# A change to a kernel

A Trainium2 kernel in Tile. Each change is traced through the code before it is run; then its result is given, and at the end why.

## The inputs

From the reference program:

~~~python
D_MODEL = 2048
BATCH = 1
SEQ = 256
DEPTH = 1
SSM_WIDTH = D_MODEL // 2
SSM_GROUP = 16
SSM_GROUPS = SSM_WIDTH // SSM_GROUP
SSM_STATE = 64
ATTN_WIDTH = D_MODEL - SSM_WIDTH
HEAD_DIM = 128
N_HEADS = ATTN_WIDTH // HEAD_DIM
DILATED_BRANCHES = ((128, 1), (512, 4), (2048, 16))
FFN_HIDDEN = ((8 * D_MODEL + 3 * 256 - 1) // (3 * 256)) * 256
IN_PROJ_WIDTH = SSM_WIDTH + 3 * ATTN_WIDTH
N_MOD = 6
DT_MIN = 1e-3
DT_MAX = 1e-1
NORM_EPS = 1e-6
MASK_VALUE = -1e30
DEPTH_2 = 2
GRID_W = 64
CTX_LEN = 256
ROPE_THETA = 10000.0
Q_BLOCK = 128
LN_EPS = 1e-6
RMS_EPS = 1e-6
A_HEADS = 8
A_Q_LORA = 768
A_KV_LORA = 512
A_NOPE = 128
A_ROPE = 64
A_V = 128
A_SCALE = (A_NOPE + A_ROPE) ** -0.5
B_HEADS = 8
B_KV_HEADS = 2
B_GROUP = B_HEADS // B_KV_HEADS
B_HEAD_DIM = 128
B_SCALE = B_HEAD_DIM ** -0.5
A_WIDTH = A_HEADS * A_V
B_WIDTH = B_HEADS * B_HEAD_DIM
ATTN_WIDTH_2 = A_WIDTH + B_WIDTH
C_EXPAND = 2
C_WIDTH = C_EXPAND * D_MODEL
C_GROUPS = 16
N_EVEN = (DEPTH_2 + 1) // 2
def setup_inputs(seed=0):
    out = dict(first_inputs(seed))
    for name, value in second_inputs(seed + 1).items():
        if name != "x":
            out[name + "_2"] = value
    return out
def setup_inputs(seed=0):
    import zlib
    import numpy as np
    out = dict(_drawn_inputs(seed))
    spreads = {}
    factors = {'norm1_w': 8.0,
     'ssm_a_re': 64.0,
     'ssm_a_im': 64.0,
     'ssm_log_dt': 64.0,
     'ssm_b_re': 64.0,
     'ssm_b_im': 64.0,
     'ssm_c_re': 64.0,
     'ssm_c_im': 64.0,
     'q_norm_w': 8.0,
     'k_norm_w': 8.0,
     'norm2_w': 8.0,
     'ctx_2': 8.0,
     'c_ctx_2': 5.682,
     'ada_b_2': 8.0,
     'ln_b_2': 4.135,
     'w_in_attn_2': 3.416,
     'wq_b_2': 8.0,
     'q_lora_norm_2': 8.0,
     'kv_lora_norm_2': 8.0,
     'wkv_b_2': 5.081,
     'q_norm_b_2': 24.734,
     'k_norm_b_2': 26.119,
     'w_out_attn_2': 3.517}
    for name, (base, spread) in spreads.items():
        noise = np.random.default_rng([zlib.crc32(name.encode()), seed]).standard_normal(out[name].shape)
        drawn = base * np.exp(spread * noise) if base else spread * noise
        out[name] = __import__('jax').numpy.asarray(drawn.astype(out[name].dtype))
    for name, factor in factors.items():
        out[name] = (out[name] * factor).astype(out[name].dtype)
    return out
~~~

## The kernel

This version passes the check below. Parts that the changes do not touch are left out, as marked.

~~~python
from contextlib import ExitStack
import concourse.bass as bass
import concourse.tile as tile
from concourse import mybir
from concourse._compat import with_exitstack
F32 = mybir.dt.float32
F32R = mybir.dt.float32r
I32 = mybir.dt.int32
AF = mybir.ActivationFunctionType
ALU = mybir.AluOpType
AX = mybir.AxisListType
PSUM = bass.MemoryType.PSUM
D = 2048
ND = D // 128
HID = 5632
EPS = 1e-6
ALPHA = 2.0 ** 0.5
# ... lines 18 to 24 stand in the diff
        self.hi_t = []
        self.lo_t = []
    def hi(self, k, t):
        return self.hi_t[k // self.per][:, k % self.per, t * 128:(t + 1) * 128]
    def lo(self, k, t):
        return self.lo_t[k // self.per][:, k % self.per, t * 128:(t + 1) * 128]
class Lane:
    def __init__(self, gen):
        self.gen = gen
        self.debt = 0.0
        self.marks = set()
        self.done = False
        self.hold = None
    def _next(self):
        try:
            r = next(self.gen)
        except StopIteration:
            self.done = True
            return
        if isinstance(r, str):
            self.marks.add(r)
        else:
            self.debt -= r
    def advance(self, amount):
        if self.done:
            return
        self.debt += amount
        while self.debt > 0 and not self.done and self.hold not in self.marks:
            self._next()
        self.debt = min(self.debt, 0.0)
# ... lines 55 to 62 left out
def kernel_body(ctx: ExitStack, tc: tile.TileContext, A, out, stop=None, dump=None):
    nc = tc.nc
    V, S, G, PE, SY = nc.vector, nc.scalar, nc.gpsimd, nc.tensor, nc.sync
    const = ctx.enter_context(tc.tile_pool(name="const", bufs=1))
    wp = ctx.enter_context(tc.tile_pool(name="wp", bufs=1))
    sl = ctx.enter_context(tc.tile_pool(name="sl", bufs=1))
    wk = ctx.enter_context(tc.tile_pool(name="wk", bufs=1))
    pp = ctx.enter_context(tc.tile_pool(name="pp", bufs=1, space=PSUM))
    dp = ctx.enter_context(tc.tile_pool(name="dp", bufs=1, space=bass.MemoryType.DRAM))
    NSLAB = 19 - T["raw"]
    NRAW = T["raw"]
    SIDE = T["side"]
# ... lines 75 to 78 left out
    def slab(shape, dt=F32):
        return sl.tile(shape, dt, name=uname("sl"), tag="sl", bufs=NSLAB)
# ... lines 81 to 87 left out
    def ps_mm():
        return pp.tile([128, 512], F32, name=uname("mm"), tag="mm", bufs=4)
    def ps_tp():
        return pp.tile([128, 512], F32, name=uname("tp"), tag="tp", bufs=2)
    def ps_at():
        return pp.tile([128, 512], F32, name=uname("at"), tag="at", bufs=2)
# ... lines 94 to 97 left out
    def mm(o, l, r, start, stop):
        PE.matmul(o, l, r, start=start, stop=stop)
# ... lines 100 to 110 left out
    S.activation(out=condT[:, 0:16], in_=pc0[:, 0:16], func=AF.Silu)
# ... lines 112 to 119 left out
        V.tensor_scalar(out=w, in0=src, scalar1=float(scale), scalar2=EPS, op0=ALU.mult, op1=ALU.add)
        V.tensor_scalar(out=yi, in0=w.bitcast(I32), scalar1=1, scalar2=None, op0=ALU.logical_shift_right)
        V.tensor_scalar(out=yi, in0=yi, scalar1=-1, scalar2=0x5F3759DF, op0=ALU.mult, op1=ALU.add)
        V.tensor_scalar(out=w, in0=w, scalar1=-0.5, scalar2=None, op0=ALU.mult)
# ... lines 124 to 134 left out
    def split(src, hi, lo):
        S.copy(hi, src)
        V.tensor_sub(lo, src, hi.bitcast(F32))
    def transposes(src, n, nt, evac):
        cpb = 512 // (nt * 128)
        for c0 in range(0, n, cpb):
# ... lines 141 to 152 left out
    def raw_tile(src, n):
        raw = wp.tile([128, 2, 512], F32, name=uname("raw"), tag="raw", bufs=NRAW)
        SY.dma_start(raw[:, :, 0:n], src.rearrange("(k p) n -> p k n", p=128))
        return raw
    def full_tile(src, n):
        tag = "wh" if count[0] % 2 else "wl"
        raw = wp.tile([128, 2, 512], F32, name=uname(tag), tag=tag, bufs=3)
        SY.dma_start(raw[:, :, 0:n], src.rearrange("(k p) n -> p k n", p=128))
        return raw
    def wtile(W, r, cols, n, ns=None):
        raw = wp.tile([128, 2, 512], F32, name=uname("raw"), tag="raw", bufs=NRAW)
        o = 0
        for c, m in cols:
            SY.dma_start(raw[:, :, o:o + m], W[r:r + 256, c:c + m].rearrange("(k p) n -> p k n", p=128))
            o += m
        if ns:
            wh, wl = ns([128, 2, 512], F32R), ns([128, 2, 512], F32R)
        else:
            wh = wp.tile([128, 2, 512], F32R, name=uname("wh"), tag="wh", bufs=3)
            wl = wp.tile([128, 2, 512], F32R, name=uname("wl"), tag="wl", bufs=3)
        split(raw[:, :, 0:n], wh[:, :, 0:n], wl[:, :, 0:n])
        return wh, wl
    def gemm_full(act, W, c0, n, nk):
        ps = [ps_mm() for _ in range(2)]
        for k2 in range(0, nk, 2):
            raw = full_tile(W[k2 * 128:(k2 + 2) * 128, c0:c0 + n], n)
            for kk in range(2):
                k = k2 + kk
                for t in range(2):
                    mm(ps[t][:, 0:n], act[k // 4][:, k % 4, t * 128:(t + 1) * 128], raw[:, kk, 0:n],
                       k == 0, k == nk - 1)
            tick()
        return ps
    def gemm(parts, W, r0, nk, c0, n, korder=None, stagger=0, ns=None, lead=0, between=None):
        ps = [ps_mm() for _ in parts]
        cols = c0 if isinstance(c0, list) else [(c0, n)]
        ks = korder or list(range(nk))
        held = []
        def products(k2, wh, wl, a, t, o):
            for k in (k2, k2 + 1):
                mm(o[:, 0:n], a.hi(k, t), wh[:, k % 2, 0:n], k == ks[0], False)
                mm(o[:, 0:n], a.hi(k, t), wl[:, k % 2, 0:n], False, False)
                mm(o[:, 0:n], a.lo(k, t), wh[:, k % 2, 0:n], False, k == ks[-1])
        for i, k2 in enumerate(ks[0::2]):
            extra = nk // 2 - stagger <= i < nk // 2 - 3 or i < lead - 3
            held.append((k2, *wtile(W, r0 + k2 * 128, cols, n, ns if extra else None)))
            if lead - 1 <= i < nk // 2 - stagger or i == nk // 2 - 1:
                for (a, t), o in zip(parts, ps):
                    for h in held:
                        products(*h, a, t, o)
                    if i == lead - 1 and t == 0:
                        between()
                held = []
            tick()
        return ps
    def ada_acc():
        return wp.tile([128, 1024], F32, name=uname("acc"), tag="acc", bufs=2)
    def ada_add(acc, raw, vec, kk, first=False):
        c = condT[:, vec + kk:vec + kk + 1]
        if first:
            V.tensor_scalar(out=acc, in0=raw, scalar1=c, scalar2=None, op0=ALU.mult)
        else:
            V.scalar_tensor_tensor(out=acc, in0=raw, scalar=c, in1=acc, op0=ALU.mult, op1=ALU.add)
    def ada_col(acc, n):
        b = ps_tp()
        for j in range(n):
            mm(b[:, j:j + 1], acc[:, j * 128:(j + 1) * 128], ones[:, 0:1], True, True)
# ... lines 220 to 228 left out
    def ada_gen(W, bc, col0, vecs, accs, row=False):
# ... lines 230 to 234 left out
        for kk in range(ND):
            raw = wp.tile([128, 2, 512], F32, name=uname("raw"), tag="raw", bufs=NRAW)
            rf = raw.rearrange("p k n -> p (k n)")
# ... lines 238 to 248 left out
    def ada_cols(accs, outs, add, mul=None):
        b = ps_tp()
        for j in range(2 * len(accs)):
            mm(b[32 * j:32 * j + 32], e0, accs[j // 2][:, (j % 2) * 512:(j % 2 + 1) * 512], True, True)
        cols = ada_turn(b, 512, 64 * len(accs))
        for i, (d, c0, bc) in enumerate(outs):
# ... lines 255 to 260 left out
    def ada_row(accs, dst):
        b = ps_tp()
        for j in range(4):
            mm(b[32 * j:32 * j + 32], e0, accs[j // 2][:, (j % 2) * 512:(j % 2 + 1) * 512], True, True)
# ... lines 265 to 268 left out
        for h in range(2):
            dst[h] = slab([128, 1024])
            SY.dma_start(dst[h], d[h:h + 1].rearrange("o j n -> o (j n)").to_broadcast([128, 1024]))
    def ada_quad(b, W, r, c0, n, last):
        m = 1024 // n
        raws = []
        for q in range(0, 4, m):
            raw = wp.tile([128, m, n], F32, name=uname("raw"), tag="raw", bufs=NRAW)
            SY.dma_start(raw, W[(r + q) * 128:(r + q + m) * 128, c0:c0 + n].rearrange("(k p) n -> p k n", p=128))
            raws.append(raw)
            yield 1.0
        for j in range(4):
            mm(b[32 * j:32 * j + 32, 0:n], cz[:, r + j], raws[j // m][:, j % m], r == 0, last)
    def ada_pe(W, i, chunks, dst, add, mul=None):
        for c in chunks:
            b = ps_mm()
            for r in range(0, ND, 4):
                yield from ada_quad(b, W, r, i * D + c * 512, 512, r == ND - 4)
            cols = ada_turn(b, 512, 128)
            o = dst[:, c * 4:c * 4 + 4]
            bc = i * ND + c * 4
# ... lines 290 to 293 left out
    def colt():
        return const.tile([128, ND], F32, name=uname("col"))
# ... lines 296 to 301 left out
    def ada_all():
        def cols(W, bc, i, v, dst, add):
            accs = [ada_acc() for _ in range(2)]
            yield from zipped(*(ada_gen(W, bc, i * D + h * 1024, [v], [accs[h]]) for h in range(2)))
            ada_cols(accs, [(dst, 8 * h, bc + i * ND + 8 * h) for h in range(2)], add)
# ... lines 307 to 311 left out
        def half(W, i, dst, add, mul):
            acc = ada_acc()
            yield from ada_gen(W, 0, i * D, [C_C], [acc])
            ada_cols([acc], [(dst, 0, i * ND)], add, mul)
        def cols1(i, dst, add, mul):
            return zipped(half(w_ada, i, dst, add, mul), ada_pe(w_ada, i, (2, 3), dst, add, mul))
# ... lines 318 to 324 left out
        for dsts, i, add in (((shl, shc), 0, 0.0), ((scl, scc), 1, 1.0)):
            for h in range(2):
                accs = [ada_acc() for _ in range(2)]
                yield from ada_gen(aw[0], 96, i * D + h * 1024, [C_C2, C_CC], accs)
                ada_cols(accs, [(d, 8 * h, 96 + i * ND + 8 * h) for d in dsts], add)
# ... lines 330 to 337 left out
    lanes["ada"] = Lane(ada_all())
    rate["ada"] = 0.0
    def add_split(act, src, ns):
        h = ns(src.shape, F32R)
        l = ns(src.shape, F32R)
        split(src, h, l)
        act.hi_t.append(h)
        act.lo_t.append(l)
    def modulated(xn, s_col, sh_col, ns=slab):
        act = Act(4)
        for c in range(0, ND, 4):
            modulate(act, xn, s_col, sh_col, ns, c)
        return act
    def modulated2(xn, s_col, sh_col, ns, dve):
        act = Act(4)
        for _ in range(4):
            act.hi_t.append(ns([128, 4, 256], F32R))
            act.lo_t.append(ns([128, 4, 256], F32R))
        def make(t):
            for g in range(4):
# ... lines 358 to 361 left out
                for c in range(4):
                    k = 4 * g + c
                    c_ = slice(c * 128, (c + 1) * 128)
                    if c >= 4 - dve:
                        V.tensor_scalar(out=f[:, c_], in0=b[:, c_], scalar1=s_col[:, k:k + 1],
                                        scalar2=sh_col[:, k:k + 1], op0=ALU.mult, op1=ALU.add)
                    else:
                        S.activation(out=f[:, c_], in_=b[:, c_], func=AF.Identity,
                                     scale=s_col[:, k:k + 1], bias=sh_col[:, k:k + 1])
                t_ = slice(t * 128, (t + 1) * 128)
                split(f.rearrange("p (c n) -> p c n", c=4), act.hi_t[g][:, :, t_], act.lo_t[g][:, :, t_])
        make(0)
        return act, lambda: make(1)
    def modulate(act, xn, s_col, sh_col, ns, k0):
        cur = {}
        def evac(b, c0, m):
            if c0 == 0:
                cur["f"] = slab([128, 4, 256])
            for c in range(m):
                k = k0 + c0 + c
                S.activation(out=cur["f"][:, c0 + c], in_=b[:, c], func=AF.Identity,
                             scale=s_col[:, k:k + 1], bias=sh_col[:, k:k + 1])
        transposes(lambda c, t: xn(k0 + c, t), 4, 2, evac)
        add_split(act, cur["f"], ns)
    b1 = ExitStack()
    sp = b1.enter_context(tc.tile_pool(name="sp", bufs=1))
    negd = sp.tile([128, 384], F32)
    cnt = sp.tile([128, 384], F32)
    maskb = sp.tile([128, 6], F32)
    cz = sp.tile([128, ND, 32], F32)
    V.memset(cz, 0.0)
    S.copy(cz[:, :, 0], condT[:, 0:16])
    def load_x(src, t, h):
# ... lines 395 to 401 stand in the diff
        s32 = pool32.pop
        are, aim = s32(), s32()
        SY.dma_start(are, A["ssm_a_re"][0].rearrange("(gg g2) n -> gg (g2 n)", g2=2))
        SY.dma_start(aim, A["ssm_a_im"][0].rearrange("(gg g2) n -> gg (g2 n)", g2=2))
        dtl = sp.tile([32, 2], F32, name=uname("dt"))
        SY.dma_start(dtl, A["ssm_log_dt"].rearrange("o (gg g2) -> (o gg) g2", g2=2))
        dt = sp.tile([32, 2], F32, name=uname("dt"))
        S.activation(out=dt, in_=dtl, func=AF.Exp)
        def tt(i0, i1, op, o=None):
            o = s32() if o is None else o
            V.tensor_tensor(out=o, in0=i0, in1=i1, op=op)
            return o
        def ts(i0, a, op0, b=None, op1=None, o=None):
            o = s32() if o is None else o
            if b is None:
                V.tensor_scalar(out=o, in0=i0, scalar1=a, scalar2=None, op0=op0)
            else:
                V.tensor_scalar(out=o, in0=i0, scalar1=a, scalar2=b, op0=op0, op1=op1)
            return o
        mag, ang = s32(), s32()
        for g in range(2):
            c = slice(64 * g, 64 * g + 64)
            V.tensor_scalar(out=mag[:, c], in0=are[:, c], scalar1=dt[:, g:g + 1], scalar2=None, op0=ALU.mult)
            V.tensor_scalar(out=ang[:, c], in0=aim[:, c], scalar1=dt[:, g:g + 1], scalar2=None, op0=ALU.mult)
        S.activation(out=mag, in_=mag, func=AF.Exp)
        trig = []
        BIG = 12582912.0
        for quarter in (0.25, 0.0):
            k = ts(ang, 1.0 / TWO_PI, ALU.mult, quarter, ALU.add)
# ... lines 431 to 440 left out
            trig.append(tt(r, mag, ALU.mult, o=r))
# ... lines 442 to 446 left out
        V.reciprocal(out=den, in_=den)
# ... lines 448 to 472 left out
        V.tensor_scalar(out=co[:, 1, 0], in0=co[:, 0, 1], scalar1=-1.0, scalar2=None, op0=ALU.mult)
# ... lines 474 to 476 left out
        def products(half):
            gs = slice(16 * half, 16 * half + 16)
            prt = [slab([128, 4, 256]) for _ in range(2)]
            pr = [prt[j // 4][:, j % 4] for j in range(8)]
            prs.append(pr)
            bre, bim = bb[:, half, 0], bb[:, half, 1]
# ... lines 483 to 497 left out
        def expand(half):
            ex = sp.tile([128, 2, 16, 128], F32, name=uname("ssm_h"), tag="ssm_h")
            for comp in range(2):
                e = ex[:, comp].rearrange("p k (j g c) -> p k j g c", j=4, g=2)
                for j in range(4):
                    for g in range(2):
                        S.activation(out=e[:, :, j, g], in_=prs[half][2 * j + comp].rearrange("p (g c) -> p g c", c=16),
                                     func=AF.Copy, scale=maskb[:, g:g + 1])
                yield 0.5
            ct = slab([128, 2, 4, 128])
            for comp in range(2):
                cx = w2([128, 4, 2, 64], "wb")
                for g in range(2):
                    S.activation(out=cx[:, :, g], in_=cn[:, comp, 4 * half:4 * half + 4], func=AF.Copy,
                                 scale=maskb[:, 2 + 2 * comp + g:3 + 2 * comp + g])
                b = ps_tp()
                for kk in range(4):
                    PE.transpose(b[:, kk * 128:(kk + 1) * 128], cx[:, kk].rearrange("p g n -> p (g n)"), ident)
# ... lines 516 to 518 left out
            V.tensor_tensor(out=cc[:, :, 16 * half:16 * half + 16], in0=c_[:, :, :, 0], in1=c_[:, :, :, 1], op=ALU.add)
            bt = sp.tile([128, 2, 16, 128], F32, name=uname("ssm_b"), tag="ssm_b", bufs=2)
            bls.append(bt)
# ... lines 522 to 529 left out
            for kk in range(4):
                for comp in range(2):
                    for i in range(4):
                        mm(b[32 * i:32 * i + 32, kk * 128:(kk + 1) * 128], ct[:, comp, kk, 32 * i:32 * i + 32],
# ... lines 534 to 543 left out
            V.tensor_tensor(out=dg, in0=ident[0:32, 0:32].unsqueeze(1).to_broadcast(shape),
                            in1=d32[:, half].rearrange("p k i -> p (k i)").unsqueeze(2).to_broadcast(shape), op=ALU.mult)
# ... lines 546 to 555 left out
            l2s.append(l2)
        def inputs(half, us, h):
            for comp in range(2):
                for q in range(2):
                    b = ps_at()
                    for g in range(8):
                        mm(b[:, g * 64:(g + 1) * 64], bls[half][:, comp, 8 * q + g], us[:, 8 * q + g], True, True)
                    copy = S.copy if q else V.tensor_copy
                    copy(h[:, comp, 16 * half + 8 * q:16 * half + 8 * q + 8, 1:65], b.rearrange("p (g n) -> p g n", n=64))
# ... lines 565 to 575 left out
        def powers():
# ... lines 577 to 580 left out
            for r in range(4):
                nxt = slab([128, 2, 32, 16])
# ... lines 583 to 589 left out
                cur = nxt
                for half in range(2):
                    o = l1[half].rearrange("p q k (r g c) -> p q k r g c", r=4, g=2)
                    for g in range(2):
                        S.activation(out=o[:, :, :, r, g], in_=cur[:, :, 16 * half:16 * half + 16], func=AF.Copy,
                                     scale=maskb[:, g:g + 1])
            l1s.extend(l1)
        def outputs(half, us, h):
            for ip in range(2):
                b = ps_at()
                for il in range(2):
                    for k in range(4):
                        g = 4 * k + 2 * ip + il
                        o = b[:, (il * 4 + k) * 64:(il * 4 + k + 1) * 64]
                        mm(o, l2s[half][:, g].rearrange("p r c -> p (r c)"), us[:, g], True, False)
                        for comp in range(2):
                            mm(o, l1s[half][:, comp, g], h[:, comp, 16 * half + g, 0:64], False, comp == 1)
                for il in range(2):
                    i = 2 * ip + il
                    for r in range(4):
                        copy = V.tensor_copy if r % 2 else S.copy
                        copy(uT[half][32 * i:32 * i + 32, :, r:256:4],
                             b[32 * r:32 * r + 32, il * 256:(il + 1) * 256].rearrange("p (k n) -> p k n", n=64))
                yield 1.0
        d32 = sp.tile([32, 2, 4, 4], F32, name="ssm_d")
        for i in range(4):
            V.tensor_copy(d32[:, :, :, i], colv[32 * i:32 * i + 32, C_D:C_D + 8].rearrange("p (h k) -> p h k", h=2))
        cc = slab([128, 2, 32, 16])
        l1s = []
        for half in range(2):
# ... lines 620 to 638 stand in the diff
    def ada_tiles(g, i, dst):
        k0, k1 = groups[g]
        n = 128 * (k1 - k0)
        m = 1024 // n
        acc = (w2([128, 512]) if i else ada_acc())[:, 0:n]
        c0 = i * D + k0 * 128
        for r in range(0, ND, m):
            raw = wp.tile([128, m, n], F32, name=uname("raw"), tag="raw", bufs=NRAW)
            SY.dma_start(raw, w_ada[r * 128:(r + m) * 128, c0:c0 + n].rearrange("(k p) n -> p k n", p=128))
            for kk in range(m):
                ada_add(acc, raw[:, kk], C_C, r + kk, r + kk == 0)
            yield
        b = ada_col(acc, k1 - k0)
        o = dst[:, k0:k1]
        V.tensor_tensor(out=o, in0=b[:, 0:k1 - k0], in1=bcol[:, i * ND + k0:i * ND + k1], op=ALU.add)
        if i == 1:
            V.scalar_tensor_tensor(out=o, in0=o, scalar=1.0, in1=colv[:, C_N1 + k0:C_N1 + k1],
                                   op0=ALU.add, op1=ALU.mult)
# ... lines 657 to 669 stand in the diff
            for n in range(2):
                h_products(ups[n], k2, n, 0, ND - 1)
                yield
    def qkv_tiles(n, g0, g1, bank):
        k0, k1 = groups[g0][0], groups[g1 - 1][1]
        o = [bank() for _ in range(2)]
        for k2 in range(k0, k1, 2):
            h_products(o, k2, n + 2, k0, k1 - 1)
            yield
        if g0 == 0:
            qkv[n] = slab([128, 2, 512])
        for t in range(2):
            d = qkv[n][:, t]
            if g0 == 0:
                S.copy(d, o[t])
            else:
                V.tensor_tensor(out=d, in0=o[t], in1=d, op=ALU.add)
    def in_tiles(g):
        yield from u_tiles(g)
        for n in SIDE[g]:
            yield from qkv_tiles(n, g, g + 1, ps_at)
    def turns(*gens):
        first, others = gens[0], list(gens[1:])
        for _ in first:
            for g in others:
                next(g, None)
            tick()
        for g in others:
            for _ in g:
                tick()
    xT = []
    xs = [[load_x(A["x"], t, h) for h in range(2)] for t in range(2)]
    first = zipped(ada_tiles(0, 0, sh1), ada_tiles(0, 1, sc1))
    ss = small([128, 2, 4], "ssx")
    for t in range(2):
        for h in range(2):
            for q in range(2):
                junk = junk_tile()
                S.activation(out=junk, in_=xs[t][h][:, q * 512:(q + 1) * 512], func=AF.Square,
                             accum_out=ss[:, t, 2 * h + q:2 * h + q + 1])
    s1 = small([128, 2], "s1")
    V.tensor_reduce(out=s1, in_=ss, axis=AX.X, op=ALU.add)
    r = rsqrt(s1, 1.0 / D, [128, 2])
    next(first)
    next(first)
    rd = w2([128, 2, 128], "wc")
    for t in range(2):
        S.activation(out=rd[:, t], in_=ident, func=AF.Copy, scale=r[:, t:t + 1])
    for c0 in range(0, ND, 2):
        b = ps_tp()
        for c in range(2):
            for t in range(2):
                o = (c * 2 + t) * 128
                k = c0 + c
                mm(b[:, o:o + 128], xs[t][k // 8][:, (k % 8) * 128:(k % 8 + 1) * 128], rd[:, t], True, True)
        if c0 % 4 == 0:
            xT.append(slab([128, 4, 256]))
        S.copy(xT[-1][:, c0 % 4:c0 % 4 + 2], b.rearrange("p (c n) -> p c n", c=2))
    for _ in first:
        pass
    bb = slab([128, 2, 2, 256])
    cn = slab([128, 2, 8, 64])
    def params():
# ... lines 733 to 745 left out
            yield
        SY.dma_start(rows[0:96, 128:256], A["ada_b_2"].rearrange("o (r p) -> (o r) p", p=128))
        yield
        pcol = ps_tp()
        PE.transpose(pcol[:, 0:128], rows[:, 0:128], ident)
        PE.transpose(pcol[:, 128:256], rows[:, 128:256], ident)
        S.copy(colv[:, C_N2:NCOL], pcol[:, C_N2:NCOL])
        S.copy(bcol[:, 96:192], pcol[:, 128:224])
        S.activation(out=condT[:, 16:48], in_=pcol[:, 16:48], func=AF.Silu)
        S.mul(qsc, pcol[:, C_QN:C_QN + 1], float(128.0 ** -0.5))
        SY.dma_start(maskb, A["k_mask"])
        for i, n in enumerate(("re", "im")):
            for half in range(2):
                SY.dma_start(bb[:, half, i].rearrange("p (g c) -> p g c", c=16),
                             A["ssm_b_" + n][0, 32 * half:32 * half + 32].rearrange("(gg g2) n c -> (g2 n) gg c", g2=2))
            SY.dma_start(cn[:, i], A["ssm_c_" + n][0].rearrange("(kk g) c n -> (g c) kk n", g=8))
            yield
        SY.dma_start(negd, A["k_negd"])
        SY.dma_start(cnt, A["k_cnt"])
    lanes["ssm"] = Lane(ssm())
    rate["ssm"] = 0.0
    lanes["ssm"].hold = "prep"
    ups = [[ps_mm() for _ in range(2)] for _ in range(2)]
    qkv = [None] * 6
    turns(ada_group(1), in_tiles(0), params())
    rate["ssm"] = T["ssm0"]
    rate["ada"] = T["ada0"]
    for g in range(2, len(groups)):
        turns(ada_group(g), in_tiles(g - 1))
    lanes["ssm"].until("prep")
# ... lines 776 to 793 stand in the diff
            tick()
    def normed(i, nt):
        src = qkv[2 * i + nt]
        col = (qsc, colv[:, C_KN:C_KN + 1])[i]
        for t in range(2):
            ss = small([128, 4], "ssh")
            for hd in range(4):
                junk = junk_tile()[:, 0:128]
                S.activation(out=junk, in_=src[:, t, hd * 128:(hd + 1) * 128], func=AF.Square,
                             accum_out=ss[:, hd:hd + 1])
            r = rsqrt(ss, 1.0 / 128, [128, 4], "rh")
            for hd in range(4):
                S.activation(out=src[:, t, hd * 128:(hd + 1) * 128], in_=src[:, t, hd * 128:(hd + 1) * 128],
                             func=AF.Copy, scale=r[:, hd:hd + 1])
        o = slab([128, 4, 256])
        def ev_qk(b, c0, m):
# ... lines 810 to 816 stand in the diff
        mm(b[:, 0:256], qt[:, 128:256], kt, True, True)
        mm(b[:, 256:384], qt[:, 0:128], kt[:, 0:128], True, True)
        s = w2([128, 384], "wb")
        V.scalar_tensor_tensor(out=s, in0=negd, scalar=float(2.0 ** -(hd + 1)), in1=b[:, 0:384],
                               op0=ALU.mult, op1=ALU.add)
        nm = small([128, 2], "nm2")
        V.tensor_reduce(out=nm[:, 0:1], in_=s[:, 0:256], axis=AX.X, op=ALU.max, negate=True)
        V.tensor_reduce(out=nm[:, 1:2], in_=s[:, 256:384], axis=AX.X, op=ALU.max, negate=True)
        ls = small([128, 2], "ls2")
        for j, c in ((0, slice(0, 256)), (1, slice(256, 384))):
            S.activation(out=s[:, c], in_=s[:, c], func=AF.Exp, bias=nm[:, j:j + 1])
            V.scalar_tensor_tensor(out=s[:, c], in0=s[:, c], scalar=1.0, in1=cnt[:, c],
                                   op0=ALU.mult, op1=ALU.mult, accum_out=ls[:, j:j + 1])
        rl = small([128, 2], "rl2")
        V.reciprocal(out=rl, in_=ls)
        for j, c in ((0, slice(0, 256)), (1, slice(256, 384))):
            S.activation(out=s[:, c], in_=s[:, c], func=AF.Copy, scale=rl[:, j:j + 1])
        return s
    def values(hd, s):
        vt = [qkv[4 + hd // 4][:, t, (hd % 4) * 128:(hd % 4 + 1) * 128] for t in range(2)]
        pb = ps_tp()
        PE.transpose(pb[:, 0:128], s[:, 256:384], ident)
        PE.transpose(pb[:, 128:256], s[:, 0:128], ident)
        PE.transpose(pb[:, 256:384], s[:, 128:256], ident)
        pT = w2([128, 384], "wc")
        S.copy(pT, pb[:, 0:384])
        ob = ps_tp()
# ... lines 844 to 851 stand in the diff
        rest(2 + nt)
        kT = normed(1, nt)
        rest(4 + nt)
        heads = range(4 * nt, 4 * nt + 4)
        s = scores(heads[0], qT, kT)
        for hd in heads:
            tick(T["hf"])
            nxt = scores(hd + 1, qT, kT) if hd != heads[-1] else None
            tick(T["hf"])
            values(hd, s)
            s = nxt
    w_out = A["w_out"][0]
    x = [slab([128, 1024]) for _ in range(4)]
# ... lines 865 to 871 stand in the diff
        dump("mixed0", x[0])
    lanes["ssm"].finish()
    rate["ada"] = T["ada2"]
    ysp, z = Act(4), Act(4)
    for i in range(2):
        S.activation(out=yT[i], in_=yT[i], func=AF.Gelu_apprx_tanh)
        add_split(ysp, yT[i], slab)
    if dump:
        dump("ygelu", yT[0].rearrange("p k n -> p (k n)"))
    for nt in range(2):
        ps = gemm([(ysp, 0), (ysp, 1)], A["ssm_w_glu"][0], 0, 8, nt * 512, 512)
        sg = [w2([128, 512]) for _ in range(2)]
        for t in range(2):
            S.activation(out=sg[t], in_=ps[t], func=AF.Sigmoid)
        zt = slab([128, 4, 256])
        def ev_z(b, c0, m):
            V.tensor_tensor(out=zt[:, c0:c0 + m], in0=b, in1=yT[nt][:, c0:c0 + m], op=ALU.mult)
        transposes(lambda c, t: sg[t][:, c * 128:(c + 1) * 128], 4, 2, ev_z)
        add_split(z, zt, slab)
    lanes["ada"].until("g1")
    ssq = [small([128, 4], "ssq") for _ in range(2)]
    xn = []
    for nt in range(4):
        ps = gemm([(z, 0), (z, 1)], w_out, 0, 8, nt * 512, 512, stagger=3 * (nt == 3))
        for t in range(2):
            m_ = xq(t, nt)
            xin = w2([128, 512])
            SY.dma_start(xin, A["x"][0, t * 128:(t + 1) * 128, nt * 512:(nt + 1) * 512])
            V.tensor_tensor(out=m_, in0=ps[t], in1=m_, op=ALU.add)
            V.tensor_tensor(out=m_, in0=m_, in1=rq(g1, nt), op=ALU.mult)
# ... lines 902 to 904 left out
            if nt == 3:
# ... lines 906 to 908 left out
                o = [slab([128, 1024]) for _ in range(2)]
# ... lines 910 to 915 left out
                xn.append(o)
    lanes["ada"].until("m2")
    lanes["ada"].debt = -T["db"][0]
    del lanes["ssm"]
# ... lines 920 to 930 left out
    def scaled(xv, t, r, sub, dst=None):
        o = dst or [slab([128, 1024]) for _ in range(2)]
        for nt in range(4):
# ... lines 934 to 936 left out
    def ln_apply(xv, stats, dst=None):
        o = []
        for t in range(2):
# ... lines 940 to 942 left out
            o.append(scaled(xv, t, r, mv[:, 0:1], dst and dst[t]))
        return o
    def bstats(xv):
        res = []
        for t in range(2):
# ... lines 948 to 950 left out
            res.append(s_)
        return res
    h2, rest2 = modulated2(lambda c, t: xn[t][c // 8][:, (c % 8) * 128:(c % 8 + 1) * 128], sc2, sh2, slab2, T['md'][0])
    def context(act):
        cx = [[load_x(A["ctx_2"], t, h) for h in range(2)] for t in range(2)]
        cv = lambda t, nt: cx[t][nt // 2][:, (nt % 2) * 512:(nt % 2 + 1) * 512]
        yield 2.0
        for t in range(2):
# ... lines 959 to 966 left out
            scaled(cv, t, r, mv[:, 0:1], cx[t])
            yield 1.5
        for c in range(0, ND, 4):
            modulate(act, lambda c, t: cx[t][c // 8][:, (c % 8) * 128:(c % 8 + 1) * 128], scc, shc, slab2, c)
            yield 3.0
    rate["ada"] = 0.5
    wg, wu, wd = A["w_ffn_gate"][0], A["w_ffn_up"][0], A["w_ffn_down"][0]
    base = 0
    for np_, parts in enumerate((6, 5)):
        gT = Act(4)
        for j in range(base, base + parts):
            ps = gemm([(h2, 0), (h2, 1)], wg, 0, ND, j * 512, 512, ns=slab2, lead=T['ld'][0] * (j == 0), between=rest2)
# ... lines 979 to 981 left out
            ps = gemm([(h2, 0), (h2, 1)], wu, 0, ND, j * 512, 512)
            for t in range(2):
                V.tensor_tensor(out=sg[t], in0=sg[t], in1=ps[t], op=ALU.mult)
            ns = slab2 if j - base < 4 else slab
            gh, gl_ = ns([128, 4, 256], F32R), ns([128, 4, 256], F32R)
            gT.hi_t.append(gh)
            gT.lo_t.append(gl_)
# ... lines 989 to 992 left out
        if np_ == 0:
            lanes["ada"].until("g2")
        last = np_ == 1
        if last:
            lanes["ada"].until("ml")
            hc = Act(4)
            lanes["cx"] = Lane(context(hc))
            rate["cx"] = T["cx"]
        st = [wk.tile([128, 4, 6], F32, name=uname("bst"), tag="bst", bufs=6) for _ in range(2)]
        for nt in range(4):
            ps = gemm([(gT, 0), (gT, 1)], wd, base * 512, parts * 4, nt * 512, 512)
            for t in range(2):
# ... lines 1005 to 1007 left out
                if last:
# ... lines 1009 to 1017 left out
    lanes["cx"].finish()
# ... lines 1019 to 1021 left out
    ckv = [slab([128, 2, 512]) for _ in range(2)]
    kvb = [slab([128, 2, 512]) for _ in range(2)]
    kpe = s2.tile([128, 4, 2, 64], F32, name="kpe")
    def keys(i, parts):
        ps = gemm(parts, wi, 0, ND, 768, 512)
        for t in range(2):
            S.copy(ckv[i][:, t], ps[t])
        ps = gemm(parts, wi, 0, ND, [(1280, 64), (2368, 256)], 320)
# ... lines 1030 to 1032 left out
        ps = gemm(parts, wi, 0, ND, 2624, 256)
# ... lines 1034 to 1038 left out
    qb = [slab([128, 1024]) for _ in range(2)]
    for nt in range(2):
        ps = gemm(two, wi, 0, ND, 1344 + nt * 512, 512)
        for t in range(2):
            S.copy(qb[t][:, nt * 512:(nt + 1) * 512], ps[t])
    cq = [slab([128, 768]) for _ in range(2)]
    for c0, n in ((0, 512), (512, 256)):
        ps = gemm(two, wi, 0, ND, c0, n)
# ... lines 1047 to 1062 left out
        V.tensor_tensor(out=t1, in0=x1, in1=si_, op=ALU.mult)
        V.tensor_tensor(out=t2, in0=x2, in1=si_, op=ALU.mult)
        V.tensor_tensor(out=x1, in0=x1, in1=co_, op=ALU.mult)
        V.tensor_tensor(out=x2, in0=x2, in1=co_, op=ALU.mult)
        V.tensor_tensor(out=x1, in0=x1, in1=t2, op=ALU.subtract)
        V.tensor_tensor(out=x2, in0=x2, in1=t1, op=ALU.add)
# ... lines 1069 to 1071 left out
        for i, c0 in enumerate(range(0, n, w)):
# ... lines 1073 to 1080 left out
        V.tensor_scalar(out=src, in0=src, scalar1=rsqrt(s1, 1.0 / n, [128, 1]), scalar2=None, op0=ALU.mult)
    def scaled_act(act, dst_h, dst_l, b, c, col):
        S.activation(out=dst_h, in_=b, func=AF.Copy, scale=col)
        V.scalar_tensor_tensor(out=dst_l, in0=b, scalar=col, in1=dst_h.bitcast(F32), op0=ALU.mult, op1=ALU.subtract)
# ... lines 1085 to 1097 left out
    def prep():
# ... lines 1099 to 1127 left out
    ym = Act(4)
    ymh, yml = [None] * 4, [None] * 4
    gaT = [None] * 4
    def gate(nt):
        ps = gemm(two, wi, 0, ND, 2880 + nt * 512, 512)
# ... lines 1133 to 1135 left out
        g = gaT[nt] = slab([128, 4, 256])
# ... lines 1137 to 1141 left out
        V.tensor_reduce(out=nm, in_=b, axis=AX.X, op=ALU.max)
        V.tensor_scalar(out=nm, in0=nm, scalar1=-float(scale), scalar2=None, op0=ALU.mult)
        p = w2([128, 512], tag)
        ls = small([128, 1], "ls")
        S.activation(out=p, in_=b, func=AF.Exp, scale=float(scale), bias=nm, accum_out=ls)
        V.reciprocal(out=ls, in_=ls)
        V.tensor_scalar(out=p, in0=p, scalar1=ls, scalar2=None, op0=ALU.mult)
        return p
    def weighted(hd, ps_, vt):
        if hd % 4 == 0:
            ymh[hd // 4] = slab2([128, 4, 256], F32R)
            yml[hd // 4] = slab2([128, 4, 256], F32R)
        pT = []
        for t in range(2):
# ... lines 1156 to 1158 left out
            pT.append(w2([128, 512], "wc"))
            S.copy(pT[t], pb)
        ob = ps_tp()
        for t in range(2):
            for k in range(4):
                mm(ob[:, t * 128:(t + 1) * 128], vt(k), pT[t][:, k * 128:(k + 1) * 128], k == 0, k == 3)
        yf = w2([128, 256])
        V.tensor_tensor(out=yf, in0=ob[:, 0:256], in1=gaT[hd // 4][:, hd % 4], op=ALU.mult)
        split(yf, ymh[hd // 4][:, hd % 4], yml[hd // 4][:, hd % 4])
    pending = []
    def flush():
        if pending:
            hd, p, vt = pending.pop(0)
            weighted(hd, p, vt)
    ckT, cqT = Act(2), Act(4)
    def latent():
        for i in range(2):
            ckT.hi_t.append(slab2([128, 2, 512], F32R))
            ckT.lo_t.append(slab2([128, 2, 512], F32R))
        def ev_ck(b, c0, m):
            scaled_act(ckT, ckT.hi_t[c0 // 2][:, c0 % 2], ckT.lo_t[c0 // 2][:, c0 % 2], b[:, 0], c0,
                       colv[:, C_KL + c0:C_KL + c0 + 1])
        transposes(lambda c, t: ckv[t // 2][:, t % 2, c * 128:(c + 1) * 128], 4, 4, ev_ck)
        for i, n in ((0, 4), (1, 2)):
            cqT.hi_t.append(slab2([128, n, 256], F32R))
            cqT.lo_t.append(slab2([128, n, 256], F32R))
        def ev_cq(b, c0, m):
            for c in range(m):
                k = c0 + c
                scaled_act(cqT, cqT.hi_t[k // 4][:, k % 4], cqT.lo_t[k // 4][:, k % 4], b[:, c], k,
# ... lines 1189 to 1200 left out
    def latent_kv(nt):
        ps = gemm(tok4, wkv, 0, 4, nt * 512, 512)
        knT[nt] = slab2([128, 2, 512])
        stg = [w2([128, 2, 256]) for _ in range(2)]
        for t in range(4):
            p4 = ps[t].rearrange("p (h two e) -> p h two e", h=2, two=2)
            S.copy(va[t][:, 2 * nt:2 * nt + 2], p4[:, :, 1])
            S.copy(stg[t // 2][:, t % 2].rearrange("p (h e) -> p h e", h=2), p4[:, :, 0])
        def ev_kn(b, c0, m):
            S.copy(knT[nt][:, c0:c0 + m], b)
        transposes(lambda c, t: stg[t // 2][:, t % 2, c * 128:(c + 1) * 128], 2, 4, ev_kn)
    def latent_q(nt):
        ps = gemm(tok2, wq, 0, 6, nt * 384, 384)
        stg = []
        for t in range(2):
# ... lines 1216 to 1221 left out
            stg.append(s_)
# ... lines 1223 to 1229 left out
        transposes(lambda c, t: stg[t][:, c * 128:(c + 1) * 128], 3, 2, ev_qn)
    def heads_b():
        for hd in range(8):
            p, g = [], hd // 4
            for t in range(2):
                b = ps_at()
                mm(b, qbT[g][:, hd % 4, t * 128:(t + 1) * 128], kbT[:, g], True, True)
                p.append(probs(b, B_SCALE, "wb" if hd % 2 else "wd"))
                yield 1.0
            flush()
            pending.append((8 + hd, p, lambda k, g=g: kvb[k // 2][:, k % 2, 256 + 128 * g:384 + 128 * g]))
            yield 1.0
    def heads_a(nt):
        p = [[], []]
        for t in range(2):
            q_ = slice(t * 128, (t + 1) * 128)
            b = [ps_at() for _ in range(2)]
            for i in range(2):
                mm(b[i], qnT[nt // 2][:, 2 * (nt % 2) + i, q_], knT[nt][:, i], True, False)
            for i in range(2):
                r_ = slice(64 * i, 64 * i + 64)
                mm(b[i], qpT[r_, nt, q_], kpT[r_], False, True)
# ... lines 1252 to 1255 left out
            for i in range(2):
                p[i].append(probs(b[i], A_SCALE, "wb" if i else "wd"))
            yield 1.0
        pending.extend((2 * nt + i, p[i], lambda k, i=i: va[k][:, 2 * nt + i]) for i in range(2))
    lanes["at"] = Lane(prep())
    rate["at"] = T["prep"]
# ... lines 1262 to 1265 left out
    rate["at"] = T["hb"]
# ... lines 1267 to 1269 left out
    va = [slab([128, 8, 128]) for _ in range(4)]
    for nt in range(4):
# ... lines 1272 to 1274 left out
    lanes["ada"].hold = None
    qpT = slab2([128, 4, 256])
    rate["at"] = T["ha"]
    for nt in range(4):
# ... lines 1279 to 1285 left out
    def norm_rows(i):
        res = []
        for src in (A["ln_g_2"], A["ln_b_2"]):
            r = [slab([128, 1024]) for _ in range(2)]
            for h in range(2):
                SY.dma_start(r[h], src[i:i + 1, h * 1024:(h + 1) * 1024].to_broadcast([128, 1024]))
            res.append(r)
        return res
    def residual(ps, nt, t, grow, stats, scale=ALPHA):
        tmp = w2([128, 512], "wb")
        V.tensor_tensor(out=tmp, in0=ps[t], in1=rq(grow, nt), op=ALU.mult)
# ... lines 1297 to 1302 left out
    def post_norm(t, stats, rows_, after=None):
        lg, lb = rows_
        mv = small([128, 2], "mv")
        V.bn_aggr(out=mv, in_=stats[t])
        r = rsqrt(mv[:, 1:2], 1.0, [128, 1])
        sm = small([128, 4], "sm")
        for nt in range(4):
            v = xq(t, nt)
            V.scalar_tensor_tensor(out=v, in0=v, scalar=mv[:, 0:1], in1=rq(lg, nt), op0=ALU.subtract, op1=ALU.mult)
        for nt in range(4):
# ... lines 1313 to 1318 left out
    def ln_sums(t, sm):
        m = small([128, 2], "lnm")
        V.tensor_reduce(out=m[:, 0:1], in_=sm, axis=AX.X, op=ALU.add)
        V.tensor_scalar(out=m[:, 0:1], in0=m[:, 0:1], scalar1=-1.0 / D, scalar2=None, op0=ALU.mult)
        sq = small([128, 4], "lnq")
        for nt in range(4):
# ... lines 1325 to 1327 left out
        V.tensor_reduce(out=v, in_=sq, axis=AX.X, op=ALU.add)
        r = rsqrt(v, 1.0 / D, [128, 1])
        V.tensor_tensor(out=m[:, 1:2], in0=m[:, 0:1], in1=r, op=ALU.mult)
        o = [slab([128, 1024]) for _ in range(2)]
        for nt in range(4):
# ... lines 1333 to 1335 left out
    ym.hi_t, ym.lo_t = ymh, yml
    lanes["ada"].until("gl")
# ... lines 1338 to 1340 left out
    for nt in range(4):
        if nt == 3:
            lanes["ada"].until("mf")
            lanes["ada"].hold = "mf"
        ps = gemm([(ym, 0), (ym, 1)], A["w_out_attn_2"][0], 0, ND, nt * 512, 512,
                  korder=list(range(8, 16)) + list(range(8)), stagger=T["stg"][0] * (nt == 3), ns=slab2)
# ... lines 1347 to 1352 left out
    V.bn_aggr(out=mv, in_=bst1)
    xn.append(scaled(xq, 1, rsqrt(mv[:, 1:2], 1.0, [128, 1]), mv[:, 0:1]))
    lanes["ada"].hold = None
    lanes["ada"].debt = -T["db"][1]
# ... lines 1357 to 1362 left out
    hf_, restf = modulated2(lambda c, t: xn[t][c // 8][:, (c % 8) * 128:(c % 8 + 1) * 128], scf, shf, slab2, T['md'][1])
    dfh, dfl = slab2([128, 4, 256], F32R), slab([128, 4, 256], F32R)
    for i in range(2):
        tab = w2([128, 2, 256], "wc")
        SY.dma_start(tab, A["k_dft"][:, i])
        split(tab, dfh[:, 2 * i:2 * i + 2], dfl[:, 2 * i:2 * i + 2])
# ... lines 1369 to 1377 left out
    for half in range(2):
        if half:
            lanes["ada"].finish()
# ... lines 1381 to 1383 left out
        yf_ = Act(4)
        for nt in range(4):
            col = half * 2048 + nt * 512
            ps = gemm(two, wf, 0, ND, col, 512, ns=slab2, lead=T['ld'][1] * (half == nt == 0), between=restf)
            uh = [wk.tile([128, 512], F32R, name=uname("wa"), tag="wa", bufs=BUFS["wa"]) for _ in range(2)]
            ul = [wk.tile([128, 512], F32R, name=uname("wc"), tag="wc", bufs=BUFS["wc"]) for _ in range(2)]
            for t in range(2):
                split(ps[t], uh[t], ul[t])
            ps = gemm(two, wf, 0, ND, 4096 + col, 512)
# ... lines 1393 to 1395 left out
            ath, atl = slab([128, 2, 512], F32R), slab([128, 2, 512], F32R)
            for dc in range(2):
                b = ps_at()
                for grp in range(2):
                    o = b[:, grp * 256:(grp + 1) * 256]
                    c_ = slice(grp * 256 + dc * 128, grp * 256 + dc * 128 + 128)
                    for t in range(2):
                        mm(o, uh[t][:, c_], dfh[:, t], t == 0, False)
                        mm(o, uh[t][:, c_], dfl[:, t], False, False)
                        mm(o, ul[t][:, c_], dfh[:, t], False, t == 1)
                b2_ = b.rearrange("p (g n) -> p g n", g=2)
                for n0, n1, o0, o1 in ((0, 129, 0, 258), (129, 256, 258, 512)):
                    h, l = (a[:, dc, o0:o1].rearrange("p (g n) -> p g n", g=2) for a in (ath, atl))
                    split(b2_[:, :, n0:n1], h, l)
            gate_t = []
            for c0 in range(0, 4, 2):
# ... lines 1412 to 1416 left out
                gate_t.append(b.rearrange("p (m n) -> p m n", m=2))
            b, b128 = ps_at(), ps_at()
            for o, i, c_ in ((b[:, 0:258], 0, slice(0, 258)), (b[:, 258:512], 1, slice(258, 512))):
                for dc in range(2):
                    h, l = (a[:, 2 + dc, i * 128:(i + 1) * 128] for a in (dfh, dfl))
                    mm(o, h, ath[:, dc, c_], dc == 0, False)
                    mm(o, l, ath[:, dc, c_], False, False)
                    mm(o, h, atl[:, dc, c_], False, dc == 1)
            for dc in range(2):
                mm(b128[0:1, 0:258], alt, ath[:, dc, 0:258], dc == 0, False)
                mm(b128[0:1, 0:258], alt, atl[:, dc, 0:258], False, dc == 1)
# ... lines 1428 to 1430 left out
            yy = slab([128, 4, 256])
# ... lines 1432 to 1443 left out
        last = half == 1
        if last:
            rows1 = norm_rows(1)
            st = [wk.tile([128, 4, 6], F32, name=uname("bst"), tag="bst", bufs=6) for _ in range(2)]
        else:
            part = [slab([128, 2, 512]) for _ in range(4)]
        for nt in range(4):
            ps = gemm([(yf_, 0), (yf_, 1)], wof, half * 2048, ND, nt * 512, 512,
                      stagger=T["stg"][1] * (last and nt == 3), ns=slab2)
            for t in range(2):
                if not last:
                    S.copy(part[nt][:, t], ps[t])
                    continue
# ... lines 1457 to 1460 left out
_INS = ["x", "c", "w_ada", "b_ada", "norm1_w", "w_in", "ssm_a_re", "ssm_a_im", "ssm_log_dt", "ssm_b_re",
        "ssm_b_im", "ssm_c_re", "ssm_c_im", "ssm_d", "ssm_w_glu", "q_norm_w", "k_norm_w", "w_out", "norm2_w",
# ... lines 1463 to 1521 left out
~~~

## The check

Each version is built for the chip and then run in the instruction-level simulator with its race detector on. The run must end, and the outputs must be finite and agree with the reference within bounds. A version can fail by a data race, a semaphore race, a deadlock, NaN or inf, wrong values, a read of memory that it has not written, or a refusal by the build. The simulator fills memory that was never written with NaN and refuses most reads of bytes that still belong to an earlier tile. Tile gives a tile its slot at its first write; tiles of one tag take their slots in the order in which the code first writes them, while other ready work may be reordered; a deadlock over slots is found when the kernel is built.

## Change 1, to the kernel above

~~~diff
--- before.py
+++ after.py
@@ -18,7 +18,7 @@
 A_SCALE = 192.0 ** -0.5
 B_SCALE = 128.0 ** -0.5
 TWO_PI = 6.283185307179586
-T = dict(groups=((0, 2), (2, 6), (6, 10), (10, 14), (14, 16)), db=(0, 6), hf=0.5, raw=5, sl=14, side=[[0, 1, 2, 3], [0, 1, 2, 3], [0, 1, 2], [0, 1, 2], []], ada0=0.0, ada=1.8, ssm0=0.6, ssm=5, md=(2, 2), ld=(3, 3), stg=(7, 7), r1=(0, 0), ada2=0.2, prep=1.6, hb=0.75, ha=1.5, cx=0.6)
+T = dict(xs=(), rs=0, groups=((0, 2), (2, 6), (6, 10), (10, 14), (14, 16)), db=(0, 6), hf=0.5, raw=5, sl=14, side=[[0, 1, 2, 3], [0, 1, 2, 3], [0, 1, 2], [0, 1, 2], []], ada0=0.0, ada=1.8, ssm0=0.6, ssm=5, md=(2, 2), ld=(3, 3), stg=(7, 7), r1=(0, 0), ada2=0.2, prep=1.6, hb=0.75, ha=1.5, cx=0.6)
 class Act:
     def __init__(self, per):
         self.per = per
@@ -395,7 +395,7 @@
         xt = slab([128, 1024])
         SY.dma_start(xt, src[0, t * 128:(t + 1) * 128, h * 1024:(h + 1) * 1024])
         return xt
-    uT = []
+    uT, us = [], []
     def ssm():
         big = sp.tile([32, 16, 128], F32, name=uname("ssm_h"), tag="ssm_h")
         pool32 = [big[:, i] for i in range(16)]
@@ -620,19 +620,13 @@
             yield from products(half)
             yield from expand(half)
         yield "prep"
-        us = [slab([128, 16, 64]) for _ in range(2)]
         h = sp.tile([128, 2, 32, 65], F32, name=uname("ssm_h"), tag="ssm_h")
         G.memset(h[:, :, :, 0:1], 0.0)
         for half in range(2):
-            for j in range(4):
-                for i in range(4):
-                    copy = V.tensor_copy if i % 2 else S.copy
-                    copy(us[half][32 * j:32 * j + 32].rearrange("p (k i) n -> p i k n", i=4)[:, i],
-                         uT[half][32 * i:32 * i + 32, :, 3 - j:256:4])
-            yield 0.7
             yield from inputs(half, us[half], h)
         yield from zipped(scan(h), powers())
         for half in range(2):
+            uT.append(slab([128, 4, 256]))
             yield from outputs(half, us[half], h)
     w_in = A["w_in"][0]
     groups = T['groups']
@@ -657,13 +651,36 @@
             for k in range(k0, k1):
                 S.activation(out=xT[k // 4][:, k % 4], in_=xT[k // 4][:, k % 4], func=AF.Identity,
                              scale=sc1[:, k:k + 1], bias=sh1[:, k:k + 1])
+            if g in T['xs']:
+                x_split(k0, k1)
     def ada_group(g):
         return zipped(ada_tiles(g, 0, sh1), ada_tiles(g, 1, sc1))
     def h_products(o, k2, n, first, last):
-        raw = full_tile(w_in[k2 * 128:(k2 + 2) * 128, n * 512:(n + 1) * 512], 512)
+        if k2 not in xh:
+            raw = full_tile(w_in[k2 * 128:(k2 + 2) * 128, n * 512:(n + 1) * 512], 512)
+            for k in (k2, k2 + 1):
+                for t in range(2):
+                    mm(o[t], xT[k // 4][:, k % 4, t * 128:(t + 1) * 128], raw[:, k % 2], k == first, k == last)
+            return
+        wh, wl = wtile(w_in, k2 * 128, [(n * 512, 512)], 512)
         for k in (k2, k2 + 1):
             for t in range(2):
-                mm(o[t], xT[k // 4][:, k % 4, t * 128:(t + 1) * 128], raw[:, k % 2], k == first, k == last)
+                h, l = (a[:, k % 2, t * 128:(t + 1) * 128] for a in (xh[k2], xl[k2]))
+                mm(o[t], h, wh[:, k % 2], k == first, False)
+                mm(o[t], h, wl[:, k % 2], False, False)
+                mm(o[t], l, wh[:, k % 2], False, k == last)
+    xh, xl, xs_ = {}, {}, {}
+    def x_split(k0, k1):
+        for k in range(k0, k1, 2):
+            if k in xh:
+                continue
+            if k // 4 not in xs_:
+                xs_[k // 4] = slab([128, 4, 256], F32R)
+            c = slice(k % 4, k % 4 + 2)
+            f, h = xT[k // 4][:, c], xs_[k // 4][:, c]
+            S.copy(h, f)
+            V.tensor_sub(f.bitcast(F32R), f, h.bitcast(F32))
+            xh[k], xl[k] = h, f.bitcast(F32R)
     def u_tiles(g):
         k0, k1 = groups[g]
         for k2 in range(k0, k1, 2):
@@ -776,18 +793,24 @@
     lanes["ssm"].hold = None
     rate["ssm"] = 0.0
     turns(in_tiles(len(groups) - 1))
-    uT += [slab([128, 4, 256]) for _ in range(2)]
     yT = uT
     for nt in range(2):
+        us.append(slab([128, 16, 64]))
         ust = [w2([128, 512]) for _ in range(2)]
         for t in range(2):
             S.copy(ust[t], ups[nt][t])
         def ev_u(b, c0, m):
-            S.copy(uT[nt][:, c0:c0 + m], b)
+            for j in range(4):
+                for i in range(4):
+                    copy = V.tensor_copy if i % 2 else S.copy
+                    copy(us[nt][32 * j:32 * j + 32].rearrange("p (k i) n -> p i k n", i=4)[:, i, c0:c0 + m],
+                         b[32 * i:32 * i + 32, :, 3 - j:256:4])
         transposes(lambda c, t: ust[t][:, c * 128:(c + 1) * 128], 4, 2, ev_u)
     rate["ada"] = T["ada"]
     rate["ssm"] = T["ssm"]
     lanes["ssm"].advance(0.01)
+    if T['rs']:
+        x_split(0, ND)
     def rest(n):
         done = sum(n in SIDE[g] for g in range(len(groups)))
         for _ in qkv_tiles(n, done, len(groups), ps_mm):
@@ -810,7 +833,7 @@
             S.activation(out=o[:, c0:c0 + m], in_=b, func=AF.Copy, scale=col)
         transposes(lambda c, t: src[:, t, c * 128:(c + 1) * 128], 4, 2, ev_qk)
         return o
-    ya = []
+    yas = Act(4)
     def scores(hd, qT, kT):
         qt, kt = qT[:, hd % 4], kT[:, hd % 4]
         b = ps_tp()
@@ -844,8 +867,9 @@
         mm(ob[:, 0:256], vt[0], pT[:, 0:256], True, False)
         mm(ob[:, 128:256], vt[1], pT[:, 256:384], False, True)
         if hd % 4 == 0:
-            ya.append(slab([128, 4, 256]))
-        S.copy(ya[-1][:, hd % 4], ob[:, 0:256])
+            yas.hi_t.append(slab([128, 4, 256], F32R))
+            yas.lo_t.append(slab([128, 4, 256], F32R))
+        split(ob[:, 0:256], yas.hi_t[-1][:, hd % 4], yas.lo_t[-1][:, hd % 4])
     for nt in range(2):
         rest(nt)
         qT = normed(0, nt)
@@ -865,7 +889,7 @@
     xq = lambda t, nt: x[nt][:, t * 512:(t + 1) * 512]
     rq = lambda g, nt: g[nt // 2][:, (nt % 2) * 512:(nt % 2 + 1) * 512]
     for nt in range(4):
-        ps = gemm_full(ya, w_out[1024:2048], nt * 512, 512, 8)
+        ps = gemm([(yas, 0), (yas, 1)], w_out, 1024, 8, nt * 512, 512)
         for t in range(2):
             S.copy(xq(t, nt), ps[t])
     if dump:
~~~

### Trace

**Step 1. Hunks.**
- `T` gains `xs=()` and `rs=0`.
- `us` joins `uT` as an empty outer list.
- `ssm()` loses the two `us` slabs, the 32-partition copies and `yield 0.7`. It now appends each `uT` slab just before `outputs(half, ...)`.
- - `ada_tiles` gains a call to `x_split` under `if g in T['xs']`.
- `h_products` gains a branch on `k2 not in xh`. `xh`, `xl`, `xs_` and `x_split` are new.
- `ev_u` writes `us[nt]` straight from PSUM, and the two early `uT` slabs go.
- `ya` becomes `yas = Act(4)`, filled by `split`: four `sl` slabs, not two.
- The second half of `w_out` uses `gemm` with `r0=1024` instead of `gemm_full`.

**Step 2. Is the new x split live?** `T['xs']` is `()`, so `g in T['xs']` is false for every g from 0 to 4. `rs=0` skips `x_split(0, ND)`. `xh` stays empty, and `if k2 not in xh` always takes the old body, with the same `full_tile` call and products, then `return`. `xh` is bound in `tile_two_blocks_kernel` before any generator holding `h_products` is advanced, since `turns` is called further down. The in-place bitcast in `x_split` never runs.

**Step 3. Layout of `us`.** The old copy put `uT[half][32*i.., k, 3-j::4]` at `us[32*j.., 4k+i, :]`. In `ev_u`, `transposes(..., 4, 2, ev_u)` gives `cpb = 512 // 256 = 2`, so `c0` is 0 then 2 with m=2, and `b` is `[128, 2, 256]`, the shape the old `S.copy(uT[nt][:, c0:c0+m], b)` accepted. First trip, j=0, i=0: the source is `b[0:32, :, 3:256:4]`, shape [32,2,64]. The destination, `"p (k i) n -> p i k n"` then `[:, 0, 0:2]`, is also [32,2,64], at rows 0 and 4. A middle trip, c0=0, j=1, i=2: source partitions 64:96, columns 2::4, into partitions 32:64, rows 2 and 6. Last, c0=2, j=3, i=3: columns 0::4 into partitions 96:128, rows 11 and 15. The index 4k+i agrees with the old one. All 4×4×4 blocks are written, so `us` holds no unwritten bytes.

The readers of `b` are ScalarE and VectorE, both of which may read PSUM. They alternate on one bank; the Trainium skill's PSUM page calls even two simultaneous reads a collision, but only within one bank and one 32-partition quadrant, and here the two engines read different quadrants. Here they access one tracked PSUM tile, and same-bank accesses by two engines inside a tile are serialised. The outputs are F32 in SBUF.

**Step 4. Who fills `us` before `inputs`?** Could the lane read `us[0]` while the list is empty? The lane sits at `"prep"`; `hold` becomes `None` with `rate["ssm"] = 0.0`, and `advance` leaves `debt` at most 0. In `turns(in_tiles(4))` a zero amount does not satisfy `while self.debt > 0`. The old body would have indexed an empty `uT` at the same place. The next call is `lanes["ssm"].advance(0.01)`, after the nt loop has appended and filled both. The name `us` is no longer assigned inside `ssm`, so it resolves to the outer list.

**Step 5. Late `uT`.** `outputs(0)` writes `uT[0]` after its append and `outputs(1)` writes `uT[1]`. For each half, ip 0 and 1, il 0 and 1 give i = 0..3, and r = 0..3 gives columns r::4 across all four k. The whole slab is written. `yT = uT` is the same list object, and its first printed use, `S.activation(out=yT[i]...)`, follows `lanes["ssm"].finish()`. By then there are two entries.

**Step 6. Is `split` from PSUM legal?** `S.copy(hi, ob)` reads PSUM and writes F32R in SBUF. `V.tensor_sub(lo, ob, hi.bitcast(F32))` has one PSUM and one SBUF tensor, inside the one-PSUM-input rule. `ob[:, 0:256]` is complete: the first product starts columns 0:256 and the second accumulates onto 128:256. Columns 0:128 were written by the start product alone. hd%4 runs 0..3 over each slab, so both `hi_t` and `lo_t` are full for two slabs.

**Step 7. The new `gemm`.** nk=8, stagger=0, lead=0. `extra` needs `4 <= i < 1` or `i < -3`, both false. `-1 <= i < 4` holds for i=0..3, so products are issued each trip. `i == lead - 1` is never true, so `between=None` is not called. i=0: rows 1024:1280 with `hi_t[0][:, 0:2]`, start at k=0. i=2: rows 1536:1792, `hi_t[1][:, 0:2]`. i=3: rows 1792:2048, k=6,7, stop at k=7 on the lo product. `gemm_full` took the same rows through `w_out[1024:2048]`. Hi·hi, hi·lo and lo·hi are kept; the missing lo·lo term is small. Two `mm` banks are taken as before. Each `raw` is consumed by `split` before `tick`, so the ada lane's use of `raw` forms no cycle with it.

**Step 8. Slabs, NSLAB = 19 − 5 = 14.** Could two more `yas` slabs overfill? After `ev_u`: xT 4, qkv 4 (n=0..3), `cc` 1, `us` 2, making 11. The old code held `uT` 2 there and then added `us` 2, so this stretch is lighter by two. At `outputs` the old total returns.

Heads of nt=0, if the ssm lane is finished: xT 4, qkv 1, 3 and 4, `uT` 2, qT and kT, `yas` 2, making 13, against 12 before. Were the lane unfinished there, the old total with `us` and `cc` would already be 15, so the passing code must be past it. The lane now has 1.4 less to yield, so it ends no later.

nt=1: xT 4, qkv 1 and 3, `uT` 2, `yas` 2 is 10. qT replaces qkv1, kT replaces qkv3, and qkv5 makes 11. After xT goes, 7, then two more `yas`. With `x`: 4+4+2 = 10.

**Step 9. The ada rows.** `ada_row` adds two slabs for `g1`. If they arrived during the nt=0 heads, the count would be 15 against 14. Ticks before those heads end: `rest(0)` 1, `rest(2)` 1, `rest(4)` 8, then eight half ticks, about 14 at 1.8, or roughly 25 units. A row over two halves of 16 tiles is about 32 loads if each costs one unit, which places it in `rest(3)` or later. There the count is at most 13. The costs and order in `ada_gen` and `ada_all` are left out, so this is an estimate. In the `x` loop, 10+2 = 12 fits.

**Step 10. Weighing.** No printed line gives a wrong index, illegal operand or unfilled read. The riskiest new access is `us[half]` read by `inputs`, closed by the full 4×4 copy in `ev_u` ahead of `advance(0.01)`. The remaining risk is a slot deadlock in the first heads if the g1 row lands early. The forecast is a pass.

Verdict before the run: it passes the check (chance of passing: 85 in 100).

### Result

The version passed the check.

## Why change 1 passed

A near version deadlocked:

~~~text
DeadlockException: Deadlock detected!
Tile wh_366_1816 (needed by I-1818, InstTensorCopy from kernel.py::136) is waiting for a slot of tag 'wh' of pool 'wp' (bufs=3); all of that tag's slots are held by wh_278_1448, wh_315_1637, wh_352_1761.
Tile sl_274_1439 (needed by I-1440, InstTensorCopy from kernel.py::681) is waiting for a slot of tag 'sl' of pool 'sl' (bufs=14); all of that tag's slots are held by sl_126_590, sl_259_1318, sl_264_1365, sl_271_1424, sl_272_1429, sl_273_1434, sl_37_177, sl_40_190, sl_43_203, sl_46_216, sl_74_320, sl_79_336, sl_84_352, sl_89_368.
[cut]
~~~

From that version to this one:

~~~diff
--- before.py
+++ after.py
@@ -19,5 +19,5 @@
 B_SCALE = 128.0 ** -0.5
 TWO_PI = 6.283185307179586
-T = dict(xs=(), rs=1, groups=((0, 2), (2, 6), (6, 10), (10, 14), (14, 16)), db=(0, 6), hf=0.5, raw=5, sl=14, side=[[0, 1, 2, 3], [0, 1, 2, 3], [0, 1, 2], [0, 1, 2], []], ada0=0.0, ada=1.8, ssm0=0.6, ssm=5, md=(2, 2), ld=(3, 3), stg=(7, 7), r1=(0, 0), ada2=0.2, prep=1.6, hb=0.75, ha=1.5, cx=0.6)
+T = dict(xs=(), rs=0, groups=((0, 2), (2, 6), (6, 10), (10, 14), (14, 16)), db=(0, 6), hf=0.5, raw=5, sl=14, side=[[0, 1, 2, 3], [0, 1, 2, 3], [0, 1, 2], [0, 1, 2], []], ada0=0.0, ada=1.8, ssm0=0.6, ssm=5, md=(2, 2), ld=(3, 3), stg=(7, 7), r1=(0, 0), ada2=0.2, prep=1.6, hb=0.75, ha=1.5, cx=0.6)
 class Act:
     def __init__(self, per):
~~~

The tightest place is the `sl` pool: `NSLAB = 19 - T["raw"]` is 14, from the code. After `ev_u` the live slabs are `xT` 4, `qkv` 4, `cc` 1 and `us` 2, eleven in all. The change keeps this low by filling `us` straight from PSUM and by putting off each `uT` slab until just before `outputs`.

The near version differs only in `rs=1`, so `x_split(0, ND)` runs there. It takes one `slab([128, 4, 256], F32R)` per four k, four in all, and 11 + 4 is 15. The message shows 14 holders, with `sl_274_1439` waiting for I-1440. Line 681, counted from the hunk headers of change 1, is `S.copy(h, f)` in `x_split`, so the waiting tile is an `xs_` slab. The holders `sl_271_1424`, `sl_272_1429` and `sl_273_1434` come just before it in number, which makes it the fourth, with the first three among the holders: 11 + 3.

By the printed code nothing frees a slot before that write. The `xT` slabs and the `xs_` slabs are last read by the `rest` products, the `qkv` slabs wait for the attention, `cc` waits for `powers`, whose `nxt` slabs are first written later under the same tag, and `us` waits for `outputs`, which needs the `l1s` that `powers` makes from those `nxt` slabs. The `wh` wait in the message fits `wtile` halves whose products need the missing slab (likely).

With `rs=0`, `if T['rs']:` skips the call, `xh` stays empty, and `if k2 not in xh` keeps the old products. The rule, that slots go in the order of first write, is stated with the check. The message shows the full tag.

On a chip. No chip run of this version is shown, and a pass in the simulator leaves that open.

The trace in hindsight. The forecast was right. Steps 2 and 8 decided it: `rs=0` keeps `x_split` from running, and "making 11" leaves three free slots of 14. The near run fits that count, since 11 + 3 holders fill the tag.



One inference in step 8 does not follow: its old total of 15 for an unfinished lane counts `cc`, which `outputs` as printed does not read. Without `cc` the old total is 14, which fits, so the old pass alone does not show that the lane was finished by those heads. Step 8 also leaves out the `nxt` slabs of `powers`, and step 10 calls the `us` read the riskiest access, though the slot count was tighter. Step 9 rested on left-out lines of `ada_gen` and `ada_all` and guessed at one unit per load; step 4 relied on the left-out `until`. The pass settles that no slot deadlock arises in the first heads, and that the late `uT` slabs find slots.

To carry over. When a flag turns on a pass that makes extra tiles of a shared tag, count the tiles live at that point against `bufs`, and check whether every release comes only after the new tiles' first writes; here one slab too many decided it.
